# A change to a kernel

A Trainium2 kernel in raw Bass. Each change is traced through the code before it is run; then its result is given, and at the end why.

## The inputs

From the reference program:

~~~python
D_MODEL = 1024
BATCH = 1
SEQ = 256
DEPTH = 2
GRID_W = 64
CTX_LEN = 256
N_MIXERS = 2
EPS = 1e-6
HY_SHORT_K = 3
HY_EMB_BANDS = 16
HY_EMB_DIM = 1 + 2 * HY_EMB_BANDS
HY_FILTER_HIDDEN = 64
HY_INNER_MLPS = 2
HY_DECAY_TARGET = 1e-2
HY_FAST_DECAY_PCT = 0.3
HY_SLOW_DECAY_PCT = 1.5
MLA_HEADS = D_MODEL // 128
MLA_NOPE = 128
MLA_ROPE = 64
MLA_QK = MLA_NOPE + MLA_ROPE
MLA_V = 128
MLA_Q_LORA = 384
MLA_KV_LORA = 256
ROPE_BASE = 10000.0
Q_BLOCK = 128
SOFTMAX_SCALE = MLA_QK ** -0.5
N_EXPERTS = 16
N_GROUPS = 4
EXPERTS_PER_GROUP = N_EXPERTS // N_GROUPS
TOPK_GROUPS = 1
TOP_K = 2
D_EXPERT = 512
D_SHARED = 512
kernel_name = "hybrid_hyena_mla_grouped_moe_dit"
F32 = jnp.float32
~~~

The reference program's inputs, by name, type and shape:

~~~text
x: float32 [1, 256, 1024]
c: float32 [1, 1024]
ctx: float32 [1, 256, 1024]
c_ctx: float32 [1024]
ada_w: float32 [2, 1024, 6144]
ada_b: float32 [2, 6144]
norm_mix_g: float32 [2, 1024]
norm_ffn_g: float32 [2, 1024]
hy_in_w: float32 [1, 1024, 3072]
hy_in_b: float32 [1, 3072]
hy_conv_w: float32 [1, 3, 3072]
hy_conv_b: float32 [1, 3072]
hy_f_w1: float32 [1, 33, 64]
hy_f_b1: float32 [1, 64]
hy_f_w2: float32 [1, 2, 64, 64]
hy_f_b2: float32 [1, 2, 64]
hy_f_w3: float32 [1, 64, 2048]
hy_sin_freq: float32 [1, 64]
hy_f_bias: float32 [1, 1024]
hy_out_w: float32 [1, 1024, 1024]
hy_out_b: float32 [1, 1024]
mla_wq_down: float32 [1, 1024, 384]
mla_q_norm_g: float32 [1, 384]
mla_wq_up: float32 [1, 384, 1536]
mla_wkv_down: float32 [1, 1024, 320]
mla_kv_norm_g: float32 [1, 256]
mla_wkv_up: float32 [1, 256, 2048]
mla_q_head_g: float32 [1, 192]
mla_k_head_g: float32 [1, 192]
mla_wo: float32 [1, 1024, 1024]
router_w: float32 [1024, 16]
router_bias: float32 [16]
exp_w1: float32 [2, 16, 1024, 512]
exp_w3: float32 [2, 16, 1024, 512]
exp_w2: float32 [2, 16, 512, 1024]
sh_w1: float32 [2, 1024, 512]
sh_w3: float32 [2, 1024, 512]
sh_w2: float32 [2, 512, 1024]
~~~

## The kernel

This version passes the check below. Parts that the changes do not touch are left out, as marked.

~~~python
from contextlib import ExitStack
import numpy as np
import concourse.bass as bass
from concourse import mybir
ACT = mybir.ActivationFunctionType
ALU = mybir.AluOpType
AX = mybir.AxisListType
F32 = mybir.dt.float32
I32 = mybir.dt.int32
P = 128
D = 1024
DC = D // P
SEQ = 256
TILES = 2 * SEQ // P
LAT_TILES = SEQ // P
DEPTH = 2
# ... lines 17 to 25 left out
H = 8
NOPE, ROPE, QK, VD = 128, 64, 192, 128
Q_LORA, KV_LORA = 384, 256
# ... lines 29 to 37 left out
T_MAX = max(EXPERT_TILES)
SLOTS = 6
# ... lines 40 to 49 left out
def shape_constants():
# ... lines 51 to 76 left out
    pos = np.ascontiguousarray(np.concatenate([t_norm, np.cos(a), -np.sin(a)], 1).T.astype(f))
# ... lines 78 to 81 left out
class Link:
    def __init__(self, eng, sem):
        self.eng, self.sem, self.n, self.off = eng, sem, 0, 0
    def __call__(self, ins):
        self.n += 1
        ins.then_inc(self.sem, 1)
        self.eng.wait_ge(self.sem, self.off + self.n)
# ... lines 89 to 93 left out
def build(nc, a, out):
    with ExitStack() as ctx:
        def sb(name, words, dt=F32):
            return ctx.enter_context(nc.sbuf_tensor(name, [P, words], dt))
        def sem(name):
            return ctx.enter_context(nc.semaphore(name))
# ... lines 100 to 103 left out
        y_d = dram("expert_out", [T_MAX * P, D])
        ring = sb("weight_ring", SLOTS * SLOT_W)
        Xt = sb("residual", TILES * D)
        blk = sb("blocks", 5 * 4096)
# ... lines 108 to 112 left out
        ints = sb("int_values", 2 * T_MAX + 2 * TILES + 4, I32)
# ... lines 114 to 116 left out
        def B(block, at, words):
            return blk[:, block * 4096 + at:block * 4096 + at + words]
# ... lines 119 to 126 left out
        X = Xt[:, :].rearrange("p (t d) -> p t d", d=D)
# ... lines 128 to 136 left out
        sel_a, sel_b = sm(TILES * E), sm(TILES * E)
        gates = sm(2 * TILES)
# ... lines 139 to 141 left out
        gain_col = sm(DC)
# ... lines 143 to 145 left out
        slot_i = ints[:, 2 * T_MAX + 1:2 * T_MAX + 1 + 2 * TILES]
        idx_cur = ints[:, 2 * T_MAX + 1 + 2 * TILES:2 * T_MAX + 3 + 2 * TILES]
        pairs_i = ints[:, 2 * T_MAX + 3 + 2 * TILES:2 * T_MAX + 4 + 2 * TILES]
# ... lines 149 to 153 left out
        def bank(k, words=512, parts=P):
            return psum[0:parts, k, 0:words]
        def banks(k, n):
            return psum[:, k:k + n, :].rearrange("p b n -> p (b n)")
        w_loaded = [sem(f"w_loaded{s}") for s in range(SLOTS)]
        w_loaded_in = [sem(f"w_loaded_in{u}") for u in range(2)]
        w_used = [sem(f"w_used{s}") for s in range(SLOTS)]
        names = """phase link_dve link_act ld_const ld_cond ld_x ld_hy ld_filt ld_taps ld_dft ld_rows ld_rows2 ld_lat ld_cols
            silu_c f_pre f_arg f_sin f_w3 f_h f_k f_kdone
            ad_done ad_ready ad_ld0 ad_ld1 ad_st0 ad_st1
            n_ssq n_var n_std n_h n_T n_hT n_st0 n_st1
            ip_pm ip_z ip_u ip_c ip_vg ip_vt ip_ve
            cv_x cv_y cv_xfree cv_inv cv_yt op_y op_x x_done
            l_down l_ssq l_var l_std l_lat l_T l_TT l_up l_hssq l_hvar l_hstd l_hn l_v l_hr l_HT l_hevac
            a_s a_m a_p a_pn a_pT a_PT a_o a_ot pool_st ordered""".split()
        S = {n: sem(n) for n in names}
        once = {n: sem(n) for n in "logits aff sel pos hot idxp idx eid rw ld ga0 ga1 comb".split()}
        moe_names = "h13 silu hid hT hidT y yev xT xTe xg0 xg1 cur yst".split()
        e_loaded = [[sem(f"expert_loaded{s}_{l}") for s in range(SLOTS)] for l in range(DEPTH)]
        e_used = [[sem(f"expert_used{s}_{l}") for s in range(SLOTS)] for l in range(DEPTH)]
        M = [once | {n: sem(f"{n}_{l}") for n in moe_names} for l in range(DEPTH)]
        loads, landed = [0] * SLOTS, [0] * SLOTS
# ... lines 176 to 196 left out
        for name, s in (("wqd", 0), ("wkvd", 1), ("wkvu", 2), ("wqu0", 3), ("wqu1", 4), ("wo0", 5), ("wo1", 2)):
# ... lines 198 to 205 left out
        def looped_pairs(eng, l):
            eng.wait_ge(M[l]["eid"], l + 1)
# ... lines 208 to 215 left out
        NORM_BASE = [0, 4, 8, 12]
        ROOT_BASE = [0, 1, 5, 6]
        TURN_BANK = [0, 4, 0, 4]
        hT = B(0, 0, 4096).rearrange("p (c t) -> p c t", c=DC)
# ... lines 220 to 224 left out
        f_rn, f_bias = f_own[:, 0:D], f_own[:, D:2 * D]
        f_pos, f_arg, f_n = (f_own[:, 2 * D + 256 * k:2 * D + 256 * (k + 1)] for k in range(3))
        f_h = [f_own[:, 2 * D + 256 * (3 + k):2 * D + 256 * (4 + k)] for k in range(3)]
# ... lines 228 to 237 left out
        vgtok = B(2, 0, 4096).rearrange("p (t d) -> p t d", d=D)
# ... lines 239 to 245 left out
        moe_S = B(1, 0, 4096).rearrange("p (t d) -> p t d", d=D)
        moe_xg = [B(2, b * D, D) for b in range(2)]
        moe_xT = [B(2, (2 + b) * D, D).rearrange("p (c n) -> p c n", c=DC) for b in range(2)]
        moe_hid = [B(3, b * FF, FF) for b in range(2)]
        moe_hidT = [B(3, (2 + b) * FF, FF).rearrange("p (c n) -> p c n", c=FC) for b in range(2)]
        moe_y = B(3, 2048, D)
        moe_rw = B(3, 3072, 128).rearrange("p (c e) -> p c e", c=DC)
# ... lines 253 to 255 left out
        moe_hot = B(4, 2048, 1024).rearrange("p (q n) -> p q n", q=2 * TILES)
        moe_hit = B(4, 3072, 2 * TILES * (T_MAX + 1)).rearrange("p (q t) -> p q t", t=T_MAX + 1)
        moe_cmp = B(4, 3272, 384)
        moe_r = [B(4, 3656 + 64 * k, 64) for k in range(3)]
# ... lines 260 to 266 stand in the diff
        qTn = B(3, 2048, 2048).rearrange("p (h t) -> p h t", h=H)
        qTr = B(4, 0, 1024).rearrange("p (h t) -> p h t", h=H // 2)
        mla_hn = B(4, 1024, H * NOPE).rearrange("p (h d) -> p h d", h=H)
        mla_hr = B(4, 2048, H * ROPE).rearrange("p (h d) -> p h d", h=H)
# ... lines 271 to 273 left out
        mla_pe = [dft_t[:, 1152 + k * ROPE:1152 + (k + 1) * ROPE] for k in range(2)]
# ... lines 275 to 277 left out
        OT = Xt[:, 2 * D:4 * D].rearrange("p (h t) -> p h t", h=H)
# ... lines 279 to 281 left out
        def mod_row(l, stream, k):
            return mod_d[l, stream:stream + 1, k * D:(k + 1) * D].partition_broadcast(P)
# ... lines 284 to 294 left out
        def load_cols(eng, l):
            for s in range(2):
                for k, which in enumerate((SCALE1, SHIFT1)):
                    eng.dma_start(mod_cols[:, k, s, :], mod_d[l, s, which * D:(which + 1) * D]
                                  .rearrange("(p c) -> p c", c=DC)).then_inc(S["ld_cols"], 16)
            eng.dma_start(gain_col, a["norm_mix_g"][l].rearrange("(p c) -> p c", c=DC)).then_inc(S["ld_cols"], 16)
        @block.sync
        def _(sp):
            def load(name, dst_words, src, i=0, shape=None):
                s, n = W[name]
                sp.wait_ge(w_used[s], n + 1 + i)
                dst = slot(s, dst_words)
                if shape:
                    dst = dst.rearrange(shape[0], **shape[1])
                sp.dma_start(dst, src).then_inc(w_loaded[s], 16)
            def ada(l, q):
                return a["ada_w"][l, :, bass.ds(q * 512, 512)].rearrange("(p c) n -> p c n", c=DC)
            k8 = ("p (c n) -> p c n", {"c": DC})
            sp.dma_start(cst[:, :], a["c_small"]).then_inc(S["ld_const"], 16)
            for s, v in enumerate((a["c"][0], a["c_ctx"])):
                sp.dma_start(cT[:, 8 * s:8 * s + 8], v.rearrange("(p c) -> p c", c=DC)).then_inc(S["ld_cond"], 16)
            dma = sp.dma_start
# ... lines 317 to 329 left out
            for u in range(4):
                load(f"ada_first{u}", 4096, ada(0, u), 0, k8)
# ... lines 332 to 339 left out
            mod_stored(sp, 4)
            load_cols(sp, 0)
            with sp.Fori(0, 4) as i:
                for u in range(2):
                    s, n = W[f"hy_in_{u}"]
                    sp.wait_ge(w_used[s], n + 1 + i)
                    src = a["hy_in_w"][0].rearrange("(p c) (q m n) -> p c q m n", c=DC, q=3, n=P)
                    dst = slot(s, 3072).rearrange("p (q c n) -> p q c n", q=3, c=DC)
                    for q in range(3):
                        sp.dma_start(dst[:, q], src[:, :, q, bass.ds(2 * i + u, 1), :].rearrange("p c o n -> p c (o n)")
                                     ).then_inc(w_loaded_in[u], 16)
                    load(f"ada0_{u}", 4096, ada(0, 4 + 2 * i + u), i, k8)
                    load(f"ada1_{u}", 4096, ada(1, 1 + 2 * i + u), i, k8)
            for k in range(4):
                load(f"ada_last{k}", 4096, ada(1, (0, 9, 10, 11)[k]), 0, k8)
            for n in range(2):
                load(f"hy_out{n}", 4096, a["hy_out_w"][0, :, n * 512:(n + 1) * 512]
                     .rearrange("(m p) n -> p m n", p=P), 0, k8)
            def experts(l):
                up = "(p c) n -> p c n"
                load(f"sh1_{l}", 4096, a["sh_w1"][l].rearrange(up, c=DC), 0, k8)
                load(f"sh3_{l}", 4096, a["sh_w3"][l].rearrange(up, c=DC), 0, k8)
                load(f"sh2_{l}", 4096, a["sh_w2"][l].rearrange(up, c=FC), 0, ("p (c n) -> p c n", {"c": FC}))
                pairs = looped_pairs(sp, l)
                def tile_weights(j, b, i=None):
                    e = sp.value_load(eid_i[0:1, bass.ds(j, 1)], min_val=0, max_val=E - 1)
                    for k, (w, c) in enumerate(((1, DC), (3, DC), (2, FC))):
                        s = 3 * b + k
                        if i is None:
                            sp.wait_ge(w_used[s], before_experts[l][s])
                        else:
                            sp.wait_ge(e_used[l][s], i + 1)
                        src = a[f"exp_w{w}"][l, bass.ds(e, 1), :, :].rearrange("o (p c) n -> p (o c) n", c=c)
                        sp.dma_start(slot(s).rearrange("p (c n) -> p c n", c=c), src).then_inc(e_loaded[l][s], 16)
                tile_weights(0, 0)
                sp.wait_ge(M[l]["xg0"], 16)
                tile_weights(1, 1)
                with sp.Fori(0, pairs) as i:
                    for b in range(2):
# ... lines 379 to 394 stand in the diff
            for n in range(2):
                load(f"wo{n}", 4096, a["mla_wo"][0, :, n * 512:(n + 1) * 512].rearrange("(h p) n -> p h n", p=P), 0, k8)
            experts(1)
        @block.tensor
        def _(pe):
            mm = pe.matmul
            for s in range(SLOTS - 1):
# ... lines 402 to 423 left out
            def filter_norm():
                pe.wait_ge(S["f_sin"], 4)
                for half in range(2):
                    for k in range(4):
                        t, side = k % 2, k // 2
                        m = mm(bank(4 + half), C(C_ONES, P),
                               f_mag[:, t, side * D + half * 512:side * D + half * 512 + 512],
# ... lines 431 to 443 left out
            def ada_piece(name, n, b, i=0):
# ... lines 445 to 447 left out
                w = piece(name).rearrange("p (c n) -> p c n", c=DC)
                for c in range(DC):
                    m = mm(mod_psum[b], scT[:, c, :], w[:, c, :], start=(c == 0), stop=(c == DC - 1))
                m.then_inc(S["ad_done"], 1)
                pe.drain().then_inc(w_used[W[name][0]], 1)
            def turn_tile(k, t):
                h, g = norm_places(k)[3], NORM_BASE[k] + t
                pe.wait_ge(S["n_h"], g + 1)
                if t >= 2:
                    pe.wait_ge(S["n_hT"], g - 1)
# ... lines 458 to 474 left out
            pe.wait_ge(S["n_hT"], NORM_TILES[0])
# ... lines 476 to 478 left out
            with pe.Fori(0, 4) as i:
                for u in range(2):
# ... lines 481 to 493 left out
                    for t in range(TILES):
# ... lines 495 to 523 left out
            def project(names, lhs, k, before):
                w = [piece(name).rearrange("p (c n) -> p c n", c=DC) for name in names]
                for t in range(NORM_TILES[k]):
                    for n in range(2):
# ... lines 528 to 532 left out
                        for c in range(DC):
# ... lines 534 to 544 left out
            def moe(l):
                m_, nt, nx = M[l], TOKEN_TILES[l], EXPERT_TILES[l]
                xT = moe_xT
                pe.wait_ge(m_["rw"], 16 * l + 16)
                for t in range(nt):
                    for c in range(DC):
                        m = mm(bank(7)[:, t * E:(t + 1) * E], hT[:, c, t * P:(t + 1) * P], moe_rw[:, c, :],
                               start=(c == 0), stop=(c == DC - 1))
                m.then_inc(m_["logits"], 1)
                def shared_piece(w, last):
                    name = f"sh{w}_{l}"
                    return W[name][0], w_loaded[W[name][0]], 16 * (LANDED[name] + 1), w_used[W[name][0]] if last else None
                def expert_piece(w, b, i):
                    s = 3 * b + (1, 3, 2).index(w)
                    return s, e_loaded[l][s], 16 * i + 16, e_used[l][s]
                def up(pieces, lhs):
                    for k, (s, loaded, count, used) in enumerate(pieces):
                        pe.wait_ge(loaded, count)
                        w = slot(s).rearrange("p (c n) -> p c n", c=DC)
                        for c in range(DC):
                            m = mm(bank(k), lhs(c), w[:, c, :], start=(c == 0), stop=(c == DC - 1))
# ... lines 566 to 589 left out
                def turn_tokens(j, b, count):
                    pe.wait_ge(m_[f"xg{b}"], count)
                    for c in range(DC):
                        m = pe.transpose(banks(2, 2)[:, c * P:(c + 1) * P], moe_xg[b][:, c::DC], ident)
                    m.then_inc(m_["xT"], 1)
                for t in range(nt):
                    up([shared_piece(w, t == nt - 1) for w in (1, 3)], lambda c, t=t: hT[:, c, t * P:(t + 1) * P])
                    if t == 0:
                        pe.wait_ge(m_["sel"], l + 1)
                        for q in range(nt + 1):
                            for r in range(min(q, nt - 1) + 1):
                                lhs = C(C_UPPER, P) if r == q else C(C_ONES, P)
                                m = mm(bank(7)[:, 64 + q * E:64 + (q + 1) * E], lhs, moe_sel[:, r, :],
                                       start=(r == 0), stop=(r == min(q, nt - 1)))
                        m.then_inc(m_["pos"], 1)
                    if t == 1:
                        pe.wait_ge(m_["hot"], l + 1)
                        for q in range(2 * nt):
                            m = mm(bank(7)[:, 192:192 + nx], moe_hot[:, q, :], moe_hit[:, q, 0:nx],
                                   start=(q == 0), stop=(q == 2 * nt - 1))
                        m.then_inc(m_["idxp"], 1)
                    if t >= 1:
                        down(t - 1, (t - 1) % 2, shared_piece(2, False), t == 1)
                    turn_hidden(t, t % 2)
                turn_tokens(0, 0, 16)
                def step(j, b, i, count):
                    pe.wait_ge(m_["xTe"], j + 1)
# ... lines 617 to 624 left out
                pairs = looped_pairs(pe, l)
                with pe.Fori(0, pairs) as i:
# ... lines 627 to 630 left out
                    down(2 * i + nt + 2, 0, expert_piece(2, 0, i + 1))
                    turn_hidden(2 * i + nt + 3, 1)
                down(2 * pairs + nt + 1, 1, expert_piece(2, 1, pairs))
# ... lines 634 to 652 stand in the diff
                is_q = n >= 4
                chunks = 3 if is_q else 2
                pe.wait_ge(S["l_TT"], n + 1)
                if n:
                    pe.wait_ge(S["l_hn"], n)
                for q in range(4):
                    if is_q:
                        name, width = f"wqu{q // 2}", 384
                        w = piece(name, 2304).rearrange("p (c n) -> p c n", c=3)[:, :, (q % 2) * 384:(q % 2) * 384 + 384]
                    else:
                        name, width = "wkvu", 512
                        w = piece(name).rearrange("p (c n) -> p c n", c=2)[:, :, q * 512:(q + 1) * 512]
                    wait_piece(pe, name)
                    for c in range(chunks):
                        m = mm(bank(2 + q, width), mla_latT[:, c, :], w[:, c, :], start=(c == 0), stop=(c == chunks - 1))
                m.then_inc(S["l_up"], 1)
            def heads_turn(n):
                pe.wait_ge(S["l_hr"], n + 1)
                for h in range(H):
                    pe.transpose(banks(6, 2)[:, h * P:(h + 1) * P], mla_hn[:, h, :], ident)
# ... lines 673 to 685 stand in the diff
            end_phase(pe, 9)
            units = [(h, t) for h in range(H) for t in range(LAT_TILES)]
            def scores(u):
# ... lines 689 to 693 left out
                mm(bank(bk), qTn[:, h, t * P:(t + 1) * P], kTn[:, h, :], start=True, stop=False)
                mm(bank(bk), qTr[r:r + 64, h // 2, t * P:(t + 1) * P], kTr[r:r + 64, h // 2, :],
# ... lines 696 to 721 left out
            project(("wo0", "wo1"), OT, 3, 2 * TILES)
# ... lines 723 to 725 left out
        def _(act):
            A = nc.scalar.activation
# ... lines 728 to 734 left out
            A(scT, cT.rearrange("p (s c) -> p c s", s=2), ACT.Silu).then_inc(S["silu_c"], 1)
            def load_rows(k):
                l = k // 2
                rows, gain = norm_places(k)[:2]
                for s in range(2 if l == 0 else 1):
                    dma(rows[:, 2 * s * D:(2 * s + 1) * D], mod_row(l, s, SCALE2)).then_inc(S["ld_rows"], 16)
                    dma(rows[:, (2 * s + 1) * D:(2 * s + 2) * D], mod_row(l, s, SHIFT2)).then_inc(S["ld_rows"], 16)
                dma(gain, row(a["norm_ffn_g"][l])).then_inc(S["ld_rows"], 16)
            def square(k, t):
                if k:
                    done, before = {1: (S["x_done"], 0), 2: (M[0]["comb"], 0), 3: (S["x_done"], TILES)}[k]
                    act.wait_ge(done, before + t + 1)
                link(A(norm_places(k)[2], X[:, t, :], ACT.Square, accum_out=ssq[:, t:t + 1]))
            def root(k, tiles, n):
                act.drain().then_inc(S["n_ssq"], 1)
                act.wait_ge(S["n_var"], ROOT_BASE[k] + n + 1)
                A(std[:, tiles], var[:, tiles], ACT.Sqrt).then_inc(S["n_std"], 1)
            def turned(k, t):
                h, g = norm_places(k)[3], NORM_BASE[k] + t
                if k % 2 == 1:
                    act.wait_ge(S["n_h"], g + 1)
                    dma(h2_d[k // 2][t * P:(t + 1) * P, :], h[:, (t % 2) * D:(t % 2 + 1) * D]).then_inc(S[f"n_st{t % 2}"], 16)
                act.wait_ge(S["n_T"], g + 1)
                A(hT[:, :, t * P:(t + 1) * P], banks(TURN_BANK[k] + 2 * (t % 2), 2).rearrange("p (c n) -> p c n", n=P),
                  ACT.Copy).then_inc(S["n_hT"], 1)
            def norm_by_tile(k):
                for t in range(NORM_TILES[k]):
                    square(k, t)
                    root(k, slice(t, t + 1), t)
# ... lines 764 to 766 left out
            def load_router(l):
                dma(moe_rw, a["router_w"].rearrange("(p c) e -> p c e", c=DC)).then_inc(M[l]["rw"], 16)
            for k in range(3):
                act.wait_ge(S["f_arg"], k + 1)
                A(f_h[k][0:HID, :], f_arg[0:HID, :], ACT.Sin).then_inc(S["f_sin"], 1)
            act.wait_ge(S["ld_x"], 32)
            for t in range(TILES):
                square(0, t)
            root(0, slice(0, TILES), 0)
            act.wait_ge(S["f_h"], 8)
            A(f_mag.rearrange("p t n -> p (t n)"), f_hfb.rearrange("p t n -> p (t n)"), ACT.Abs).then_inc(S["f_sin"], 1)
            for t in range(TILES):
# ... lines 779 to 781 left out
            with act.Fori(0, 4) as i:
                for u in range(2):
                    m_ = 2 * i + u
                    act.wait_ge(S["ip_pm"], m_ + 1)
                    for o, part in enumerate((1, 2, 0)):
                        act.wait_ge(S["ip_z"], 3 * m_ + o + 1)
                        act.wait_ge(S["ip_c"], 3 * m_ + o + 1)
                        A(ip_u[:, o, :, 1:SEQ + 1], bank(3 * u + o).rearrange("p (s t) -> p s t", s=2), ACT.Identity,
# ... lines 790 to 799 left out
            def moe_loads(l):
                dma(moe_g2[:, 0, :], mod_row(l, 0, GATE2)).then_inc(M[l]["ld"], 16)
                if l == 0:
                    dma(moe_g2[:, 1, :], mod_row(l, 1, GATE2)).then_inc(M[l]["ld"], 16)
            end_phase(act, 6)
            moe_loads(0)
            mod_stored(act, 24)
            load_cols(act, 1)
            act.wait_ge(S["pool_st"], 16)
            def moe(l):
                m_, nt, nx = M[l], TOKEN_TILES[l], EXPERT_TILES[l]
                act.wait_ge(m_["logits"], l + 1)
                A(moe_aff[:, 0:nt * E], bank(7)[:, 0:nt * E], ACT.Sigmoid).then_inc(m_["aff"], 1)
                def silu(g, b):
                    act.wait_ge(m_["h13"], g + 1)
                    A(moe_hid[b], bank(0), ACT.Silu).then_inc(m_["silu"], 1)
                def hidden_t(g, b):
                    act.wait_ge(m_["hT"], g + 1)
                    A(moe_hidT[b].rearrange("p c n -> p (c n)"), bank(4), ACT.Copy).then_inc(m_["hidT"], 1)
                def result(g, dst):
                    act.wait_ge(m_["y"], g + 1)
                    A(dst, banks(5, 2), ACT.Copy).then_inc(m_["yev"], 1)
                def expert_result(j, first=False):
# ... lines 823 to 826 left out
                    act.dma_start(y_d.rearrange("(t p) d -> p t d", p=P)[:, bass.ds(j, 1), :]
# ... lines 828 to 839 left out
                pairs = looped_pairs(act, l)
                with act.Fori(0, pairs) as i:
                    for u in range(2):
                        silu(2 * i + nt + 2 + u, u)
                        expert_result(2 * i + 1 + u)
                        hidden_t(2 * i + nt + 2 + u, u)
# ... lines 846 to 852 stand in the diff
                if l == 0:
                    square(2, nt - 1)
            moe(0)
            root(2, slice(0, TILES), 0)
            for t in range(TILES):
# ... lines 858 to 861 left out
            def latent(n):
                is_q, k = n >= 4, 2 * (n % 2)
                width = Q_LORA if is_q else KV_LORA
                act.wait_ge(S["l_down"], n + 1)
                m = A(mla_sq[:, 0:width], bank(0, width), ACT.Square, accum_out=ssq[:, k:k + 1])
                if not is_q:
                    link(m)
                    m = A(mla_sq[:, 0:ROPE], psum[:, 0, KV_LORA:KV_LORA + ROPE], ACT.Square,
                          accum_out=ssq[:, k + 1:k + 2])
                link(m)
                act.drain().then_inc(S["l_ssq"], 1)
# ... lines 873 to 878 stand in the diff
                    act.wait_ge(S["l_v"], n + 1)
                for h in range(H):
                    src = psum[:, 2 + h // 2, (h % 2) * QK:(h % 2) * QK + QK] if n >= 4 else \
                        psum[:, 2 + h // 2, (h % 2) * 256:(h % 2) * 256 + NOPE]
                    link(A(mla_sq[:, 0:src.shape[1]], src, ACT.Square, accum_out=hssq[:, h:h + 1]))
# ... lines 884 to 891 stand in the diff
                h, t = u // 2, u % 2
                act.wait_ge(S["a_m"], u + 1)
                A(a_P[:, u % 4, :], bank((0, 1, 6, 7)[u % 4]), ACT.Exp, bias=a_nm[:, u % 4:u % 4 + 1], scale=SM_SCALE,
                  accum_out=a_sum[:, u % 4:u % 4 + 1])
                act.drain().then_inc(S["a_p"], 1)
                if u >= 1:
# ... lines 898 to 901 left out
                    A(a_PT[:, hv % 2, :, tv * P:(tv + 1) * P], bank(2 + v % 2).rearrange("p (k n) -> p k n", n=P),
                      ACT.Copy).then_inc(S["a_PT"], 1)
            act.wait_ge(S["a_pT"], 16)
            act.wait_ge(S["a_o"], 6)
            A(a_PT[:, 1, :, P:2 * P], bank(3).rearrange("p (k n) -> p k n", n=P), ACT.Copy).then_inc(S["a_PT"], 1)
# ... lines 907 to 914 left out
        def _(dve):
            link = Link(dve, S["link_dve"])
            tt, ts, stt, cp = dve.tensor_tensor, dve.tensor_scalar, dve.scalar_tensor_tensor, dve.tensor_copy
            red = dve.tensor_reduce
            dve.wait_ge(S["f_pre"], 1)
            link(cp(hy_par, bank(7, 120)))
# ... lines 921 to 932 left out
            def taps():
# ... lines 934 to 944 left out
                dve.memset(f_hfb[0:1, 0, D:2 * D], 0.0).then_inc(S["f_h"], 1)
            def even_odd():
                dve.wait_ge(S["f_w3"], 9)
                dve.wait_ge(S["f_h"], 8)
                link(dve.reciprocal(f_rn, banks(4, 2)))
                link(tt(f_sd[:, 0], f_hfb[:, :, 0:D], f_hfb[:, :, D:2 * D], ALU.add))
                tt(f_sd[:, 1], f_hfb[:, :, 0:D], f_hfb[:, :, D:2 * D], ALU.subtract).then_inc(S["f_h"], 1)
            def transform():
                dve.wait_ge(S["ld_dft"], 32)
                mod_stored(dve, 4)
                for j in range(8):
                    comp, ft, half = j // 4, (j // 2) % 2, j % 2
                    dve.wait_ge(S["f_k"], j + 1)
                    cols = slice(half * 512, half * 512 + 512)
                    tt(f_K[:, 2 * comp + ft, cols], bank(j % 4), f_rn[:, cols], ALU.mult).then_inc(S["f_kdone"], 1)
                    if comp == 0:
                        dve.wait_ge(S["f_kdone"], j + 1)
                        link(tt(f_K[:, ft, cols], f_K[:, ft, cols], f_bias[:, cols], ALU.add))
# ... lines 963 to 971 left out
            def norm_var(k):
                dve.wait_ge(S["n_ssq"], ROOT_BASE[k] + 1)
                ts(var[:, 0:TILES], ssq[:, 0:TILES], 1.0 / D, EPS, ALU.mult, ALU.add).then_inc(S["n_var"], 1)
            def norm_scale(k):
                h = norm_places(k)[3]
                dve.wait_ge(S["n_std"], ROOT_BASE[k] + 1)
                link(dve.reciprocal(rstd[:, 0:TILES], std[:, 0:TILES]))
                for t in range(TILES):
                    g = NORM_BASE[k] + t
                    if t >= 2:
                        dve.wait_ge(S["n_T"], g - 1)
                    ts(h[:, (t % 2) * D:(t % 2 + 1) * D], X[:, t, :], rstd[:, t:t + 1], None, ALU.mult
                       ).then_inc(S["n_h"], 1)
# ... lines 985 to 992 stand in the diff
            sine_argument(0)
            for n in range(4):
# ... lines 995 to 1004 left out
            def norm_rows(k):
                rows, gain = norm_places(k)[:2]
                dve.wait_ge(S["ld_rows"], {1: 80, 3: 80 + 48}[k])
                for s in range(NORM_TILES[k] // 2):
                    r = rows[:, 2 * s * D:(2 * s + 1) * D]
                    link(stt(r, r, 1.0, gain, ALU.add, ALU.mult))
            def norm_tile(k, t):
                rows, gain, junk, h = norm_places(k)
                g, s, n = NORM_BASE[k] + t, t // 2, ROOT_BASE[k] + t + 1
                hb = h[:, (t % 2) * D:(t % 2 + 1) * D]
                dve.wait_ge(S["n_ssq"], n)
                ts(var[:, t:t + 1], ssq[:, t:t + 1], 1.0 / D, EPS, ALU.mult, ALU.add).then_inc(S["n_var"], 1)
# ... lines 1017 to 1021 left out
                link(stt(hb, X[:, t, :], rstd[:, t:t + 1], rows[:, 2 * s * D:(2 * s + 1) * D], ALU.mult, ALU.mult))
                tt(hb, hb, rows[:, (2 * s + 1) * D:(2 * s + 2) * D], ALU.add).then_inc(S["n_h"], 1)
# ... lines 1024 to 1026 left out
            with dve.Fori(0, 4) as i:
                link.enter(i, 2 * 6)
                for u in range(2):
                    m_ = 2 * i + u
                    cp(pm[u], par[:, :, bass.ds(m_, 1)].rearrange("p v o -> p (v o)")).then_inc(S["ip_pm"], 1)
# ... lines 1032 to 1057 left out
            for k in range(4):
                half = k // 2
                cols = slice(half * 512, half * 512 + 512)
# ... lines 1061 to 1085 left out
            for t in range(TILES):
                for n in range(2):
                    j = 2 * t + n
                    cols = slice(n * 512, n * 512 + 512)
                    dve.wait_ge(S["op_y"], j + 1)
                    tmp = op_t[:, j % 2]
                    tt(tmp, bank(j % 4), op_rows[:, 0, cols], ALU.add).then_inc(S["op_x"], 1)
                    dve.wait_ge(S["op_x"], j + 1)
                    link(tt(tmp, tmp, op_rows[:, 1 + t // 2, cols], ALU.mult))
                    m = tt(X[:, t, cols], X[:, t, cols], tmp, ALU.add)
# ... lines 1096 to 1100 left out
            def moe(l):
                m_, nt, nx = M[l], TOKEN_TILES[l], EXPERT_TILES[l]
# ... lines 1103 to 1105 left out
                aff, sb_, w0, w1 = moe_aff[:, 0:nte], moe_r[0][:, 0:nte], moe_r[1][:, 0:nte], moe_r[2][:, 0:nte]
                pair, gs, g1, g2 = moe_pair[:, 0:nt * G, :], moe_g4[0][:, 0:nt * G], moe_g4[1][:, 0:nt * G], moe_g4[2][:, 0:nt]
                dve.wait_ge(m_["aff"], l + 1)
                link(tt(v3(sb_), v3(aff), bc(router_b, 1, nt), ALU.add))
# ... lines 1110 to 1133 left out
                tt(moe_sel[:, 0:nt, :].rearrange("p t e -> p (t e)"), sa, sb2, ALU.add).then_inc(m_["sel"], 1)
                for k, s_ in enumerate((sa, sb2)):
                    link(tt(w1, s_, aff, ALU.mult))
                    link(red(gates[:, k * TILES:k * TILES + nt], v3(w1), AX.X, ALU.add))
                link(tt(best, gates[:, 0:nt], gates[:, TILES:TILES + nt], ALU.add))
                link(dve.reciprocal(best, best))
                for k in range(2):
                    gk = gates[:, k * TILES:k * TILES + nt]
# ... lines 1142 to 1144 left out
                    tt(moe_hid[b], moe_hid[b], bank(1), ALU.mult).then_inc(m_["hid"], 1)
                def tokens_t(j, b):
                    dve.wait_ge(m_["xT"], j + 1)
                    cp(moe_xT[b].rearrange("p c n -> p (c n)"), banks(2, 2)).then_inc(m_["xTe"], 1)
                hidden(0, 0)
                dve.wait_ge(m_["pos"], l + 1)
                cnt = bank(7)[:, 64 + nt * E:64 + (nt + 1) * E]
                link(ts(cnt16, cnt, 0.0, None, ALU.is_gt))
                for k in range(1, nt):
                    link(stt(cnt16, cnt, float(k * P), cnt16, ALU.is_gt, ALU.add))
                link(dve.memset(scan[0], 0.0))
                link(dve.memset(scan[1], 0.0))
                link(cp(scan[0][:, E:2 * E], cnt16))
# ... lines 1158 to 1166 left out
                ts(pairs_i, scan[src][:, 2 * E - 1:2 * E], 0.5, -0.75, ALU.mult, ALU.add).then_inc(m_["eid"], 1)
# ... lines 1168 to 1172 left out
                cp(slot_i[:, 0:2 * nt], sl)
# ... lines 1174 to 1182 left out
                for k in range(2):
                    h_ = moe_hit[:, k * nt:(k + 1) * nt, 0:nx]
                    m = tt(h_, h_, bc(C(C_TOK, nt), 2, nx), ALU.mult)
                m.then_inc(m_["hot"], 1)
                hidden(1, 1)
                dve.wait_ge(m_["idxp"], l + 1)
                dve.memset(idx_i[:, nx:nx + 1], 0)
                cp(idx_i[:, 0:nx], bank(7)[:, 192:192 + nx]).then_inc(m_["idx"], 1)
                for t in range(2, nt):
                    hidden(t, t % 2)
                tokens_t(0, 0)
# ... lines 1194 to 1198 left out
                dve.wait_ge(m_["ld"], 32 + 16 * l)
# ... lines 1200 to 1203 left out
                pairs = looped_pairs(dve, l)
                with dve.Fori(0, pairs) as i:
                    for u in range(2):
                        hidden(2 * i + nt + 2 + u, u)
# ... lines 1208 to 1214 stand in the diff
                    tt(X[:, t, :], X[:, t, :], yb, ALU.add).then_inc(m_["comb"], 1)
            moe(0)
# ... lines 1217 to 1220 left out
            def latent(n):
                is_q, k = n >= 4, 2 * (n % 2)
                width = Q_LORA if is_q else KV_LORA
                dve.wait_ge(S["l_ssq"], n + 1)
                ts(var[:, 0:1], ssq[:, k:k + 1], 1.0 / width, EPS, ALU.mult, ALU.add).then_inc(S["l_var"], 1)
                dve.wait_ge(S["l_std"], n + 1)
# ... lines 1227 to 1232 stand in the diff
                dve.wait_ge(S["l_T"], n + 1)
                if n:
                    dve.wait_ge(S["l_up"], n)
                for c in range(chunks):
                    g = (0 if is_q else 3) + c
                    m = ts(mla_latT[:, c, :], bank(1)[:, c * P:(c + 1) * P], lat_g[:, g:g + 1], None, ALU.mult)
                m.then_inc(S["l_TT"], 1)
# ... lines 1240 to 1250 stand in the diff
                else:
                    link(ts(hssq, hssq, ssq[:, 2 * (n % 2) + 1:2 * (n % 2) + 2], 1.0 / QK, ALU.add, ALU.mult))
# ... lines 1253 to 1258 stand in the diff
                        pair_r = hrstd[:, 2 * b:2 * b + 2]
                        tt(mla_hn[:, 2 * b:2 * b + 2, :], src[:, :, 0:NOPE], bc(pair_r, 2, NOPE), ALU.mult)
                        m = tt(mla_hr[:, 2 * b:2 * b + 2, :], src[:, :, NOPE:QK], bc(pair_r, 2, ROPE), ALU.mult)
                else:
# ... lines 1263 to 1270 stand in the diff
                m = tt(mla_hr, mla_hr, bc(gain[:, NOPE:QK], 1, H), ALU.mult)
                if is_q or n < LAT_TILES:
# ... lines 1273 to 1282 left out
                    link(tt(t4[3], x1, sin, ALU.mult))
                    tt(x1, t4[0], t4[1], ALU.subtract)
# ... lines 1285 to 1299 stand in the diff
                cp(OT[:, h, :], bank(4 + h % 2, SEQ)).then_inc(S["a_ot"], 1)
            def probs(u):
# ... lines 1302 to 1321 left out
            for t in range(LAT_TILES):
                for n in range(2):
                    j = 2 * t + n
                    cols = slice(n * 512, n * 512 + 512)
                    dve.wait_ge(S["op_y"], 2 * TILES + j + 1)
                    tmp = o_t[:, j % 2]
                    tt(tmp, bank(j), o_gate[:, cols], ALU.mult).then_inc(S["op_x"], 1)
                    dve.wait_ge(S["op_x"], 2 * TILES + j + 1)
                    m = tt(X[:, t, cols], X[:, t, cols], tmp, ALU.add)
# ... lines 1331 to 1337 left out
        def _(pool):
            def moe(l):
                m_, nt, nx = M[l], TOKEN_TILES[l], EXPERT_TILES[l]
                pool.wait_ge(m_["idx"], l + 1)
# ... lines 1342 to 1354 left out
                pairs = looped_pairs(pool, l)
                with pool.Fori(0, pairs) as i:
                    for u in range(2):
                        pool.wait_ge(m_["xT"], 2 * i + 2 + u)
                        gather(2 * i + 3 + u, 1 - u)
# ... lines 1360 to 1370 stand in the diff
            def bias_piece(q, b):
                pool.dma_start(mod_piece[b], flat_bias[bass.ds(q * 512, 512)].rearrange("(o n) -> o n", o=1)
                               .partition_broadcast(2)).then_inc(S[f"ad_ld{b}"], 16)
            def store_piece(n, l, q, b, count, then=None):
# ... lines 1375 to 1381 left out
            for b in range(2):
                pool.dma_start(B(4, 0, D)[32 * b:32 * b + 2, :].rearrange("p (k n) -> p k n", k=2),
                               flat_bias[0:2 * D].rearrange("(k two n) -> two k n", two=2, n=512)[b]
# ... lines 1385 to 1401 left out
            pool.dma_start(y_d[first_unsure * P:, :].rearrange("(t p) d -> p t d", p=P),
                           bc(dft_t[:, 0:D], 1, T_MAX - first_unsure)).then_inc(S["pool_st"], 16)
            moe(0)
            moe(1)
            pool.wait_ge(M[1]["comb"], TILES + LAT_TILES)
            pool.dma_start(out[0].rearrange("(t p) d -> p t d", p=P), X[:, 0:LAT_TILES, :]).then_inc(S["pool_st"], 16)
            pool.wait_ge(S["pool_st"], 32)
INPUTS = ["x", "c", "ctx", "c_ctx", "ada_w", "ada_b", "norm_mix_g", "norm_ffn_g", "hy_in_w", "hy_in_b", "hy_conv_w",
          "hy_conv_b", "hy_f_w1", "hy_f_b1", "hy_f_w2", "hy_f_b2", "hy_f_w3", "hy_sin_freq", "hy_f_bias", "hy_out_w",
          "hy_out_b", "mla_wq_down", "mla_q_norm_g", "mla_wq_up", "mla_wkv_down", "mla_kv_norm_g", "mla_wkv_up",
          "mla_q_head_g", "mla_k_head_g", "mla_wo", "router_w", "router_bias", "exp_w1", "exp_w3", "exp_w2", "sh_w1",
          "sh_w3", "sh_w2"]
def kernel(**inputs):
# ... lines 1415 to 1420 left out
    out = nc.dram_tensor("out", [1, SEQ, D], F32, kind="ExternalOutput").ap()
    build(nc, aps, out)
    return run(nc, [arrays], core_ids=[0]).results[0]["out"]
~~~

## The check

Each version is built for the chip and then run in the instruction-level simulator with its race detector on. The run must end, and the outputs must be finite and agree with the reference within bounds. A version can fail by a data race, a semaphore race, a deadlock, NaN or inf, wrong values, a read of memory that it has not written, or a refusal by the build. The simulator fills memory that was never written with NaN and refuses most reads of bytes that still belong to an earlier tile. The race detector takes semaphore waits and drains, with what follows from them, as order. Queue order serves between TensorE's matmuls and transposes, except in the row-tile case below; on another engine it does not order a compute instruction's write after an earlier compute instruction's read, whatever the distance. It also counts as data races, when nothing orders them, two engines on one PSUM bank and 32-partition quadrant, reads included; two matmuls from different row tiles of one tiling mode into one bank and quadrant; and two Pool instructions in which different Q7 cores both read or both write the same 16 partitions, the cores being counted from each operand's start partition. A wait on an engine's compute instruction covers its earlier compute instructions. Most reads of SBUF or PSUM bytes last written under another tensor's name are refused, padding included.

## Change 1, to the kernel above

~~~diff
--- before.py
+++ after.py
@@ -260,7 +260,7 @@
         moe_pair = B(4, 3848, 96).rearrange("p (g s) -> p g s", s=6)
         moe_g4 = [B(4, 3944 + 16 * k, 16) for k in range(3)]
         moe_slot = B(4, 3992, 4 * TILES)
-        moe_gat = B(0, 0, 4096).rearrange("p (b k d) -> p b k d", b=2, k=2)
+        moe_gat = blk[:, 0:8 * D].rearrange("p (t k d) -> p t k d", t=TILES, k=2)
         a_V = B(1, 0, 4096).rearrange("p (t d) -> p t d", d=D)
         kTn = B(2, 0, 4096).rearrange("p (h t) -> p h t", h=H)
         kTr = B(3, 0, 2048).rearrange("p (h t) -> p h t", h=H // 2)
@@ -379,16 +379,14 @@
                         tile_weights(2 * i + 2 + b, b, i)
                 return pairs
             pairs = experts(0)
-            for s in range(3):
+            for s in range(SLOTS):
                 sp.wait_ge(e_used[0][s], pairs + 1)
-            load("wqd", 3072, a["mla_wq_down"][0].rearrange("(p c) n -> p c n", c=DC), 0, k8)
+            for b in range(2):
+                sp.wait_ge(M[0][f"ga{b}"], 64)
             load("wkvd", 2560, a["mla_wkv_down"][0].rearrange("(p c) n -> p c n", c=DC), 0, k8)
             load("wkvu", 4096, a["mla_wkv_up"][0].rearrange("(c p) n -> p c n", p=P), 0,
                  ("p (c n) -> p c n", {"c": 2}))
-            for s in range(3, SLOTS):
-                sp.wait_ge(e_used[0][s], pairs + 1)
-            for b in range(2):
-                sp.wait_ge(M[0][f"ga{b}"], 64)
+            load("wqd", 3072, a["mla_wq_down"][0].rearrange("(p c) n -> p c n", c=DC), 0, k8)
             for n in range(2):
                 load(f"wqu{n}", 2304, a["mla_wq_up"][0, :, n * 768:(n + 1) * 768].rearrange("(c p) n -> p c n", p=P),
                      0, ("p (c n) -> p c n", {"c": 3}))
@@ -634,19 +632,22 @@
             moe(0)
             norm_turn(2)
             end_phase(pe, 8)
-            def latent(n):
+            def latent_down(n):
                 is_q, tile = n >= 4, n % 4
-                name, width, chunks = ("wqd", Q_LORA, 3) if is_q else ("wkvd", KV_LORA + ROPE, 2)
+                name, width = ("wqd", Q_LORA) if is_q else ("wkvd", KV_LORA + ROPE)
                 w = piece(name, DC * width).rearrange("p (c n) -> p c n", c=DC)
                 wait_piece(pe, name)
+                if n:
+                    pe.wait_ge(S["l_lat"], n)
                 for c in range(DC):
                     m = mm(bank(0, width), hT[:, c, tile * P:(tile + 1) * P], w[:, c, :],
                            start=(c == 0), stop=(c == DC - 1))
                 m.then_inc(S["l_down"], 1)
+            def latent_turn(n):
                 if n >= 2:
                     pe.wait_ge(S["l_hevac"], n - 1)
                 pe.wait_ge(S["l_lat"], n + 1)
-                for c in range(chunks):
+                for c in range(3 if n >= 4 else 2):
                     m = pe.transpose(bank(1)[:, c * P:(c + 1) * P], mla_lat[:, c * P:(c + 1) * P], ident)
                 m.then_inc(S["l_T"], 1)
             def heads_up(n):
@@ -673,13 +674,18 @@
                 for h in range(H // 2):
                     m = pe.transpose(bank(1)[:, h * P:(h + 1) * P], B(4, 2048 + h * P, P), ident)
                 m.then_inc(S["l_HT"], 1)
-            latent(0)
-            heads_up(0)
+            latent_down(0)
+            latent_turn(0)
+            latent_down(1)
             for n in range(6):
-                if n < 5:
-                    latent(n + 1)
-                    heads_up(n + 1)
-                heads_turn(n)
+                heads_up(n)
+                if n >= 1:
+                    heads_turn(n - 1)
+                if n + 2 < 6:
+                    latent_down(n + 2)
+                if n + 1 < 6:
+                    latent_turn(n + 1)
+            heads_turn(5)
             pe.drain().then_inc(w_used[W["wqd"][0]], 1)
             for name in ("wkvd", "wkvu", "wqu0", "wqu1"):
                 pe.sem_inc(w_used[W[name][0]], 1)
@@ -846,7 +852,7 @@
                 expert_result(2 * pairs + 1)
                 for t in range(nt):
                     act.wait_ge(m_[f"ga{t % 2}"], 64 * l + 32 * (t // 2 + 1))
-                    A(moe_gat[:, t % 2, 0, :], moe_gat[:, t % 2, 0, :], ACT.Copy, scale=gates[:, t:t + 1]
+                    A(moe_gat[:, t, 0, :], moe_gat[:, t, 0, :], ACT.Copy, scale=gates[:, t:t + 1]
                       ).then_inc(m_["yev"], 1)
                     if l == 0 and t >= 1:
                         square(2, t - 1)
@@ -873,6 +879,7 @@
                 act.wait_ge(S["l_var"], n + 1)
                 A(std[:, 0:1], var[:, 0:1], ACT.Sqrt).then_inc(S["l_std"], 1)
             latent(0)
+            latent(1)
             for n in range(6):
                 act.wait_ge(S["l_up"], n + 1)
                 if n < 4:
@@ -884,8 +891,8 @@
                 act.drain().then_inc(S["l_hssq"], 1)
                 act.wait_ge(S["l_hvar"], n + 1)
                 A(hstd, hvar, ACT.Sqrt).then_inc(S["l_hstd"], 1)
-                if n < 5:
-                    latent(n + 1)
+                if n + 2 < 6:
+                    latent(n + 2)
             end_phase(act, 9)
             dma(o_gate, mod_row(1, 0, GATE1)).then_inc(S["ld_rows2"], 16)
             for u in range(16):
@@ -985,8 +992,8 @@
             def norm_modulate(k):
                 dve.wait_ge(S["ld_cols"], 80 * (k // 2 + 1))
                 link(stt(mod_cols[:, 0], mod_cols[:, 0], 1.0, bc(gain_col, 1, 2), ALU.add, ALU.mult))
-                dve.wait_ge(S["n_hT"], NORM_BASE[k] + TILES)
                 for s in range(2):
+                    dve.wait_ge(S["n_hT"], NORM_BASE[k] + LAT_TILES * (s + 1))
                     for c in range(DC):
                         part = hT[:, c, s * SEQ:(s + 1) * SEQ]
                         ts(part, part, mod_cols[:, 0, s, c:c + 1], mod_cols[:, 1, s, c:c + 1], ALU.mult, ALU.add)
@@ -1208,7 +1215,7 @@
                         tokens_t(2 * i + 3 + u, 1 - u)
                 for t in range(nt):
                     dve.wait_ge(m_[f"ga{t % 2}"], 64 * l + 32 * (t // 2 + 1))
-                    ya, yb = (moe_gat[:, t % 2, k, :] for k in range(2))
+                    ya, yb = (moe_gat[:, t, k, :] for k in range(2))
                     dve.wait_ge(m_["yev"], 2 * pairs + nt + 3 + t)
                     link(stt(yb, yb, gates[:, TILES + t:TILES + t + 1], ya, ALU.mult, ALU.add))
                     link(tt(yb, yb, moe_g2[:, t // 2, :], ALU.mult))
@@ -1227,6 +1234,8 @@
                 link(dve.reciprocal(rstd[:, 0:1], std[:, 0:1]))
                 if not is_q:
                     link(cp(mla_pe[n % 2], psum[:, 0, KV_LORA:KV_LORA + ROPE]))
+                if n:
+                    dve.wait_ge(S["l_T"], n)
                 ts(mla_lat[:, 0:width], bank(0, width), rstd[:, 0:1], None, ALU.mult).then_inc(S["l_lat"], 1)
             def latent_turned(n):
                 is_q, chunks = n >= 4, 3 if n >= 4 else 2
@@ -1240,11 +1249,19 @@
             def values_out(n):
                 dve.wait_ge(S["l_up"], n + 1)
                 cp(a_V[:, n, :].rearrange("p (h d) -> p h d", d=VD), up4[:, :, NOPE:256]).then_inc(S["l_v"], 1)
+            def heads_out(n):
+                dve.wait_ge(S["l_HT"], n + 1)
+                nope, rope = (qTn, qTr) if n >= 4 else (kTn, kTr)
+                cols = slice((n % 4) * P, (n % 4 + 1) * P)
+                cp(nope[:, :, cols], banks(6, 2).rearrange("p (h n) -> p h n", n=P))
+                cp(rope[:, :, cols], bank(1).rearrange("p (h n) -> p h n", n=P)).then_inc(S["l_hevac"], 1)
             latent(0)
             latent_turned(0)
-            values_out(0)
+            latent(1)
             for n in range(6):
                 is_q, tile = n >= 4, n % 4
+                if not is_q:
+                    values_out(n)
                 dve.wait_ge(S["l_hssq"], n + 1)
                 if is_q:
                     ts(hvar, hssq, 1.0 / QK, EPS, ALU.mult, ALU.add).then_inc(S["l_hvar"], 1)
@@ -1253,6 +1270,8 @@
                     ts(hvar, hssq, EPS, None, ALU.add).then_inc(S["l_hvar"], 1)
                 dve.wait_ge(S["l_hstd"], n + 1)
                 link(dve.reciprocal(hrstd, hstd))
+                if n:
+                    dve.wait_ge(S["l_HT"], n)
                 if is_q:
                     for b in range(4):
                         src = psum[:, 2 + b, 0:384].rearrange("p (h d) -> p h d", d=QK)
@@ -1263,8 +1282,12 @@
                     tt(mla_hr, bc(mla_pe[n % 2], 1, H), bc(hrstd, 2, ROPE), ALU.mult)
                     m = tt(mla_hn, up4[:, :, 0:NOPE], bc(hrstd, 2, NOPE), ALU.mult)
                 m.then_inc(S["l_hn"], 1)
-                if n < 5:
-                    latent(n + 1)
+                if n:
+                    heads_out(n - 1)
+                if n + 1 < 6:
+                    latent_turned(n + 1)
+                if n + 2 < 6:
+                    latent(n + 2)
                 dve.wait_ge(S["l_hn"], n + 1)
                 gain = mla_g[:, 0:QK] if is_q else mla_g[:, QK:2 * QK]
                 link(tt(mla_hn, mla_hn, bc(gain[:, 0:NOPE], 1, H), ALU.mult))
@@ -1285,15 +1308,7 @@
                     tt(x2, t4[2], t4[3], ALU.add).then_inc(S["l_hr"], 1)
                 else:
                     m.then_inc(S["l_hr"], 1)
-                if n < 5:
-                    latent_turned(n + 1)
-                if n < 3:
-                    values_out(n + 1)
-                dve.wait_ge(S["l_HT"], n + 1)
-                nope, rope = (qTn, qTr) if is_q else (kTn, kTr)
-                cols = slice(tile * P, (tile + 1) * P)
-                cp(nope[:, :, cols], banks(6, 2).rearrange("p (h n) -> p h n", n=P))
-                cp(rope[:, :, cols], bank(1).rearrange("p (h n) -> p h n", n=P)).then_inc(S["l_hevac"], 1)
+            heads_out(5)
             end_phase(dve, 9)
             def head_out(h):
                 dve.wait_ge(S["a_o"], h + 1)
@@ -1360,11 +1375,9 @@
                 pool.wait_ge(m_["yst"], 32 * pairs + 32)
                 pool.sem_inc(S["ordered"], 1)
                 for t in range(nt):
-                    if t >= 2:
-                        pool.wait_ge(m_["comb"], t - 1)
                     for k in range(2):
                         nc.gpsimd.indirect_dma_start(
-                            moe_gat[:, t % 2, k, :], None, y_d[:, :],
+                            moe_gat[:, t, k, :], None, y_d[:, :],
                             bass.IndirectOffsetOnAxis(ap=slot_i[:, k * nt + t:k * nt + t + 1], axis=0)
                         ).then_inc(m_[f"ga{t % 2}"], 16)
             flat_bias = a["ada_b"].rearrange("l n -> (l n)")
~~~

### Trace

1. Hunks in order.
 - `moe_gat` becomes `blk[:, 0:8 * D]` viewed [P, t=4, k=2, d=1024]: blocks 0 and 1 instead of block 0.
 - SP: waits on `e_used[0][0..5]` and `ga0/ga1 >= 64` move ahead of all MLA loads, and `wqd` goes after `wkvu`.
 - PE: `latent` splits into `latent_down` (bank 0) and `latent_turn` (bank 1), with a new wait on `l_lat`; the six-step loop is re-pipelined.
 - ACT: `moe_gat[:, t]`; `latent` runs two ahead.
 - DVE: `norm_modulate` waits per half on `n_hT`; `moe_gat[:, t]`; `latent` waits on `l_T`; new `heads_out`, and the loop is reordered with an `l_HT` wait.
 - Pool: the `comb` wait before gathers t >= 2 is removed; the destination index is t.

2. Footprint of `moe_gat`. 8 * 1024 = 8192 words, exactly blocks 0 and 1, since `B` strides by 4096. Tiles t=0,1 lie in block 0 and t=2,3 in block 1. With nt=4 in layer 0 all eight planes are used; with nt=2 in layer 1 only block 0 is, so `a_V` in block 1 is not touched by layer 1's gathers. Block 1 also holds `moe_S`. Could a gather hit `moe_S` while it is still read? Its readers are in lines left out (around 1200-1203). If they are the DVE instructions before `looped_pairs(dve, l)`, they precede `hidden(...)` in the loop, whose `hid` increments lead through PE and ACT to `yst`, and Pool waits `yst >= 32 * pairs + 32`. The printed chain fits, but the unseen lines prevent a full closure. The scratch of `square(2, ...)` comes from `norm_places`, also left out.

3. The gathers on Pool, layer 0. Before the change, t=2 first passed `pool.wait_ge(m_["comb"], t - 1)`, that is comb >= 1, and t=3 passed comb >= 2. Now the loop issues, with no wait:
 - t=0: k=0,1, each +16 on `ga0`;
 - t=1: k=0,1, each +16 on `ga1`;
 - t=2: k=0,1, each +16 on `ga0`;
 - t=3: k=0,1, each +16 on `ga1`.
 The buffer reuse that comb protected is gone, since each t has its own planes. Did comb protect anything else?

4. The consumers. ACT and DVE both wait `m_[f"ga{t % 2}"], 64 * l + 32 * (t // 2 + 1)`. For l=0, t=0 that is `ga0 >= 32`; for t=2, `ga0 >= 64`. Four DMAs totalling 64 can now be in flight on `ga0` when the wait for 32 is evaluated. The value 32 can be reached by both t=0 gathers, or by a mixture such as 10+10 from t=0 and 6+6 from t=2. The Trainium skill's page "DMA: Bandwidth & Descriptors" says that sixteen engines finish independently and that two DMAs in flight on one semaphore let a wait pass before the earlier one has landed.

5. Does anything else order them? All gathers come from Pool, through one queue. The same page says that nothing orders DMAs across the 16 engines and that only the full completion count does. Between issues, nothing printed waits on `ga0`. In the old code, t=2 was issued after comb >= 1; that DVE increment follows DVE's wait `ga0 >= 32`, with ACT's matching wait ordered ahead through `yev`. So the removed line kept the increments of t=2 behind the waits for t=0. `ga1` at 32 loses the same order between t=1 and t=3. `M = [once | ...]` shares these semaphores across layers, but layer 1 adds only one pair to each: 64 + 32 = 96, with no second pair behind it. The fault therefore sits in layer 0: a wait for 32 that different increments can meet, and behind it ACT's scaling of `moe_gat[:, 0, 0, :]` can meet bytes not yet landed.

6. `norm_modulate`. For k=0 the waits are `n_hT >= 2`, then 4; for k=2, 10, then 12. ACT raises `n_hT` once per tile in order, and half s uses columns s*256 to s*256+255, which are tiles 2s and 2s+1. ACT's later tile writes lie in other columns. It closes.

7. SP loads. Slots of `wkvd`, `wkvu`, `wqd` are 1, 2, 0, and the counters are per slot, so swapping order across slots changes no count. The awaited `e_used` and `ga` values arise from MoE 0, which needs none of these loads. No cycle.

8. MLA pipeline, deadlock. PE: down0, turn0, down1, up0, down2, turn1, up1, heads_turn0, down3, turn2, and so on. DVE: latent0, turned0, latent1, then per n. First trip: down1 needs `l_lat >= 1`, from latent0; latent1 needs `l_T >= 1`, from turn0; up0 needs `l_TT >= 1`. At n=0 DVE reaches turned1, needing turn1, which needs `l_lat >= 2`, given by latent1. At n=1 DVE waits `l_HT >= 1`: heads_turn0 follows up1 and needs `l_hr >= 1`, given at the end of n=0. turn2 needs `l_hevac >= 1`, from heads_out(0), which DVE runs before turned2. The last trip: heads_turn4, then heads_turn5 with `l_hr >= 6`, which DVE raises after heads_out(4). All are satisfiable.

9. MLA overwrites. Bank 0: down2 waits `l_lat >= 2`, after DVE's read and the linked `mla_pe` copy. Bank 1: turn1 follows up0's `l_TT >= 1`, and heads_turn0 follows up1's `l_TT >= 2`. `mla_pe[0]` is rewritten by latent(2) after a linked reciprocal, which covers the earlier read at n=0. `ssq` columns 0-1 are rewritten by ACT's latent(2) after `l_hvar >= 1`, which follows DVE's linked read. `mla_lat` is guarded by the `l_T` wait. `mla_hn` is guarded by the `l_HT` wait.

10. Weighing. The MLA reordering, the SP order and the half-wise modulation hold on the printed lines; block 1's sharing stays partly unseen. The fault in steps 4 and 5 is independent of timing: on every schedule the t=0 and t=2 increments of `ga0` are unordered against the wait for 32. It comes in MoE 0, ahead of MLA. The forecast is a semaphore race on `ga0`/`ga1`, with a data race on the gathered tiles as the nearest alternative name.

Verdict before the run: it fails with a semaphore race (chance of passing: 6 in 100).

### Result

The version failed with a semaphore race.

~~~text
SemaphoreRace: Activation (I-2627) waits for semaphore $201 ga0 >= 32, which can be met by Pool (I-4691) (incremented it to 16), Pool (I-4694) (incremented it to 32) and also by Pool (I-4703) (incremented it to 48), Pool (I-4706) (incremented it to 64): on hardware the wait may pass after either.
~~~

## Trying a fix

Steps 4 and 5 found this: Activation's `ga0 >= 32` is the t = 0 wait; Pool's 16 and 32 are that tile's gathers, 48 and 64 those of t = 2. With both pairs on `ga0` and the wait for 32 kept, the second pair must follow the first's increments; `ga1` needs the same. A Pool wait supplies it without `comb`.

~~~diff
--- before.py
+++ after.py
@@ -1376,4 +1376,6 @@
                 pool.sem_inc(S["ordered"], 1)
                 for t in range(nt):
+                    if t >= 2:
+                        pool.wait_ge(m_[f"ga{t % 2}"], 64 * l + 32)
                     for k in range(2):
                         nc.gpsimd.indirect_dma_start(
~~~

Pool's wait for 32 puts the increments to 48 and 64 after both that the t = 0 and t = 1 waits count, so neither wait can be met by a mixture. No count changes, layer 1 has no t >= 2, and the awaited gathers are already issued, so no cycle arises. The four destinations stay. The remaining risk is block 1: a left-out reader of `moe_S` or the scratch of `square(2, ...)` could race with the later gathers. Chance of passing: 77 in 100.

The patched version passed the check.

The pass confirms that Pool's wait closes the race on `ga0` and shows none on `ga1`; the patched version was not run on a chip. It cures the fault and keeps the eight planes. Given up is the overlap of tile 0's gathers with those of tiles 2 and 3, and of tile 1's with tile 3's; consumption still holds nothing back. The forecast's block 1 risk rested on left-out lines and did not show.

## Why change 1 failed

The rule is point-wise: an increment that a wait did not count is safe if ordered after that wait, or after the increments it counted. The Trainium skill's DMA page gives the ground, since only full completion counts show landed data. Before the change, `comb` supplied the first order; private planes made it needless for reuse, not for counting. A chip could be harmed (not run): ACT may scale bytes not yet landed.

The trace in hindsight. Steps 4 and 5 decided it, and they hold: the message's increments are those that step 4 adds up.

Step 5's twin fault on `ga1`, tiles 1 and 3, is not in the message, likely because the first race stopped the run; the patched line covers both semaphores through `t % 2`.

Step 2 rested on left-out lines about readers of `moe_S` and the scratch of `square`. The patched version keeps the eight-plane `moe_gat` and the MLA reordering of steps 8 and 9, so its pass settles those doubts for this check, though not for a chip.

To carry over. When separate buffers let a wait before DMA issue be dropped, check whether that wait also kept later increments of a shared completion semaphore behind earlier waits on it, or behind the increments that those waits count. If it did, issue the later group after those waits or after the increments they count, or give the groups semaphores of their own, or use one wait for their total.
